# A change to a kernel

A Trainium2 kernel in raw Bass. Each change is traced through the code before it is run; then its result is given, and at the end why.

## The inputs

From the reference program:

~~~python
D_MODEL = 1024
BATCH = 1
SEQ = 256
DEPTH = 1
GDN_HEADS = 8
GDN_DK = 128
GDN_DV = 128
GDN_CONV = 4
CHUNK = 64
SC_WIDTH = D_MODEL
SC_CONV = 3
D_FF_RAW = (8 * D_MODEL + 2) // 3
D_FF = (D_FF_RAW + 255) // 256 * 256
EPS = 1e-6
N_MOD = 6
QK_W = GDN_HEADS * GDN_DK
V_W = GDN_HEADS * GDN_DV
QKV_W = 2 * QK_W + V_W
Q_OFF = 0
K_OFF = Q_OFF + QK_W
V_OFF = K_OFF + QK_W
Z_OFF = V_OFF + V_W
A_OFF = Z_OFF + V_W
BETA_OFF = A_OFF + GDN_HEADS
SCB_OFF = BETA_OFF + GDN_HEADS
SCC_OFF = SCB_OFF + SC_WIDTH
SCX_OFF = SCC_OFF + SC_WIDTH
GA_OFF = SCX_OFF + SC_WIDTH
GB_OFF = GA_OFF + D_MODEL
IN_COLS = GB_OFF + D_MODEL
DEPTH_2 = 2
N_MIXERS = 2
N_GLA = (DEPTH_2 + 1) // 2
N_MLA = DEPTH_2 // 2
GLA_HEADS = 4
GLA_DK = D_MODEL // 2 // GLA_HEADS
GLA_DV = D_MODEL // GLA_HEADS
GLA_GATE_RANK = 16
GLA_TAU = 16.0
GLA_CHUNK = 64
MLA_HEADS = 8
MLA_NOPE = 128
MLA_ROPE = 64
MLA_VDIM = 128
MLA_Q_RANK = 384
MLA_KV_RANK = 256
ROPE_THETA = 10000.0
Q_BLOCK = 128
def setup_inputs(seed=0):
    out = dict(first_inputs(seed))
    for name, value in second_inputs(seed + 1).items():
        if name != "x":
            out[name + "_2"] = value
    return out
def setup_inputs(seed=0):
    import zlib
    import numpy as np
    out = dict(_drawn_inputs(seed))
    spreads = {}
    factors = {'norm1_w': 5.473,
     'gdn_norm_w': 8.0,
     'norm2_w': 8.0,
     'norm_mix_2': 2.739,
     'norm_ffn_2': 3.241,
     'gla_g_out_2': 5.718,
     'mla_g_q_2': 8.0,
     'mla_g_kv_2': 8.0,
     'final_norm_2': 2.864}
    for name, (base, spread) in spreads.items():
        noise = np.random.default_rng([zlib.crc32(name.encode()), seed]).standard_normal(out[name].shape)
        drawn = base * np.exp(spread * noise) if base else spread * noise
        out[name] = jnp.asarray(drawn.astype(out[name].dtype))
    for name, factor in factors.items():
        out[name] = (out[name] * factor).astype(out[name].dtype)
    return out
~~~

## The kernel

This version passes the check below. Parts that the changes do not touch are left out, as marked.

~~~python
from contextlib import ExitStack
import numpy as np
import concourse.bass as bass
from concourse import mybir
F32 = mybir.dt.float32
I32 = mybir.dt.int32
ALU = mybir.AluOpType
ACT = mybir.ActivationFunctionType
AX_X = mybir.AxisListType.X
P = 128
EPS = 1e-6
CHUNK = 64
# ... lines 13 to 20 left out
class Stream:
    slots_filled = {}
    slot_user = {}
    blocks = 0
    def __init__(self, n, per, first, wide=1):
        cls = Stream
        self.n, self.per, self.wide = n, per, wide
        self.slots = [first + j * wide for j in range(per)]
        self.block0 = cls.blocks
        self.fill0, self.free = [], []
        for j, s in enumerate(self.slots):
            spans = range(s, s + wide)
            self.free.append(max(cls.slot_user.get(x, 0) for x in spans))
            self.fill0.append(cls.slots_filled.get(s, 0))
            cls.slots_filled[s] = self.fill0[-1] + n
            for x in spans:
                cls.slot_user[x] = self.block0 + (n - 1) * per + j + 1
        cls.blocks += n * per
        self.end = cls.blocks
    def landed(self, i, j):
        return 16 * self.fill0[j] + 16 * i + 16
    def done(self, i, j):
        return self.block0 + i * self.per + j + 1
def program(nc, a, out):
    x, c1, c2, pos = a["x"], a["c"], a["c_2"], a["positions_2"]
    SEQ, D = x.shape[1:]
    KB = D // P
    NT = SEQ // P
# ... lines 49 to 53 left out
    FB = DFF // P
# ... lines 55 to 58 left out
    H2 = 4
# ... lines 60 to 63 left out
    H3 = 8
    NOPE, ROPE = 128, 64
    QR, KVR = a["mla_w_q_up_2"].shape[1], a["mla_w_kv_up_2"].shape[1]
    QB, KVB = QR // P, KVR // P
    MLA_COLS = QR + KVR + ROPE
    ADA = 512
    T = SEQ
    ctx = ExitStack()
    with ctx:
        S = Signals(ctx, nc)
        def sb(name, shape, dt=F32):
            return ctx.enter_context(nc.sbuf_tensor(name, shape, dt))
        bank = [ctx.enter_context(nc.psum_tensor(f"bank{n}", [P, 512], F32)) for n in range(8)]
        ADA_BANK = bank[7]
        HALF = 9
        SLOT = KB * P
        ring = sb("ring", [P, 2 * HALF * SLOT])
        ada_w = sb("ada_w", [P, 2, KB // 2, ADA])
        ada_acc = sb("ada_acc", [P, ADA])
        xT = sb("xT", [P, KB, T])
        hT = sb("hT", [P, KB, T])
        big = sb("big", [P, 4 * KB, T])
        rstd = sb("rstd", [P, T])
        lnb = sb("lnb", [P, 2 * T])
        ident = sb("ident", [P, P])
# ... lines 89 to 99 left out
        mod = sb("mod", [P, 160])
        nscale = sb("nscale", [P, KB])
        cact = sb("cact", [P, 2 * KB])
        evac = sb("evac", [P, 4, T])
# ... lines 104 to 106 left out
        sq = big[:, 3 * KB:4 * KB, :]
# ... lines 108 to 126 left out
        def piece(shape):
            n = int(np.prod(shape))
            ap = scratch[:, taken[0]:taken[0] + n]
            taken[0] += n
            assert taken[0] <= SCRATCH, taken[0]
            if len(shape) == 2:
                ap = ap.rearrange("p (a b) -> p a b", a=shape[0])
            elif len(shape) == 3:
                ap = ap.rearrange("p (a b c) -> p a b c", a=shape[0], b=shape[1])
            elif len(shape) == 4:
                ap = ap.rearrange("p (a b c d) -> p a b c d", a=shape[0], b=shape[1], c=shape[2])
            return ap
# ... lines 139 to 175 left out
        DV2 = 2
# ... lines 177 to 200 left out
        lat = piece((NT, QR + KVR + ROPE))
        lat_sq = piece((QR,))
        lat_ss = piece((NT, 2))
        lat_ln = piece((NT, 2))
        lat_rn = piece((NT, 2))
        cqT = piece((QB, T))
        ckvT = piece((KVB, T))
# ... lines 208 to 214 stand in the diff
        neg3 = piece((3, P))
        sc3 = piece((2, 3 * P))
        p3 = piece((2, 3 * P))
# ... lines 218 to 221 left out
        pT3 = piece((2, 3 * P))
# ... lines 223 to 232 left out
        Stream.slots_filled, Stream.slot_user, Stream.blocks = {}, {}, 0
        st_h1 = Stream(H1, 9, 0)
        st_pb = Stream(1, 8, HALF)
        st_pa = Stream(KB // 2, 2, 0)
        st_o1 = Stream(KB // 4, 4, 4)
# ... lines 238 to 249 stand in the diff
            return ring[:, s * SLOT:s * SLOT + kb * n].rearrange("p (k n) -> p k n", k=kb)
        SPREAD1 = [4, 8, 14, 0, 12] + [2, 2] * (LEVELS - 1) + [2] + [2] * 6 + [0]
        SPREAD1[-1] = 9 * KB - sum(SPREAD1)
# ... lines 253 to 266 left out
        early = [ada_w[:, :].rearrange("p a k n -> p (a k) n")] + \
                [ring[:, s * SLOT:(s + 4) * SLOT].rearrange("p (k n) -> p k n", k=KB) for s in (HALF, HALF + 4)] + \
                [big[:, KB:3 * KB, :].rearrange("p b t -> p (b t)").rearrange("p (k n) -> p k n", k=KB)]
        acc_early = [ada_acc[:, :], LTm.rearrange("p a b c -> p (a b c)")[:, 0:ADA]]
        M_HEAD, M_PROJ = PRE, PRE + H1 - 1
# ... lines 272 to 277 stand in the diff
        @block.sync
        def _(sp):
            def load_ada(m, w, col):
                u = m - len(early) + 1
                for h in range(2):
                    sp.wait_ge(S("ada_used"), 2 * u + h - 1)
                    rows = w[:, h * D // 2:(h + 1) * D // 2, bass.ds(col, ADA)].rearrange("l (k p) n -> p (l k) n", p=P)
                    sp.dma_start(ada_w[:, h], rows).then_inc(S(f"ada_landed{h}"), 16)
            def load_block(st, i, j, src):
                sp.dma_start(src[0], src[1]).then_inc(S(f"landed{st.slots[j]}"), 16)
            def stream(st, src, extra=None, used=lambda j: j):
                for j in range(st.per):
                    if st.free[j]:
                        sp.wait_ge(S("gemm_done"), st.free[j])
                    load_block(st, 0, j, src(0, j))
                if extra:
                    extra(0)
                with sp.Fori(1, st.n) as i:
                    for j in range(st.per):
                        sp.wait_ge(S("gemm_done"), st.done(i - 1, used(j)))
# ... lines 298 to 303 stand in the diff
            sp.dma_start(crows[3 * KB:9 * KB, :], rows(a["b_ada"], 6 * KB)).then_inc(S("c_landed"), 16)
            sp.dma_start(xtok, x[0].rearrange("(n p) d -> p n d", p=P)).then_inc(S("x_landed"), 16)
            for m, dst in enumerate(early):
                sp.dma_start(dst, kview(a["w_ada"][0])[:, :, m * ADA:(m + 1) * ADA]).then_inc(S(f"early{m}"), 16)
            for n, table in enumerate(tables):
                for r, src in table:
                    sp.dma_start(vrows[r:r + src.shape[0], n, :], src).then_inc(S("rows_landed"), 16)
            sp.dma_start(wab[:, :, :], kview(w_in)[:, :, AB_OFF:AB_OFF + 2 * H1]).then_inc(S("rows_landed"), 16)
            sp.dma_start(head_rows[:, 0, :], a["gdn_dt_bias"].broadcast_to([P, H1])).then_inc(S("rows_landed"), 16)
            sp.dma_start(head_rows[:, 1, :], a["gdn_a_log"].broadcast_to([P, H1])).then_inc(S("rows_landed"), 16)
            sp.dma_start(pos_i[:, :], pos.rearrange("a (n p) -> (a n) p", p=P)).then_inc(S("rows_landed"), 16)
            wv = kview(w_in)
            def ada1(i):
# ... lines 317 to 324 stand in the diff
            wo = kview(a["w_o"][0])
            def ada3(i):
                load_ada(M_WO + i, a["ada_w_2"][bass.ds(i, 1)], 11 * ADA)
            stream(st_o1, lambda i, j: (slot(st_o1.slots[j]), wo[:, :, bass.ds(i * 4 * P + j * P, P)]), extra=ada3)
# ... lines 329 to 333 left out
            stream(st_d1, lambda i, j: (slot(st_d1.slots[j], FB), wd[:, :, bass.ds(i * 2 * P + j * P, P)]))
            wg = kview(a["gla_w_in_2"][0])
            sp.wait_ge(S("head_out"), H1)
            sp.dma_start(wglr, wg[:, :, R_OFF2 + D:R_OFF2 + D + RANK]).then_inc(S("glr_landed"), 16)
# ... lines 338 to 344 stand in the diff
                stream(st_d, lambda i, j: (slot(st_d.slots[j], FB), wd[:, :, bass.ds(i * 2 * P + j * P, P)]))
            ffn_stream(st_f2, st_d2, 0, lambda i: load_ada(M_FFN2 + i, a["ada_w_2"][1:2], i * ADA))
            sp.wait_ge(S("gemm_done"), st_lat.free[0])
            sp.dma_start(slot(HALF, KB, MLA_COLS), kview(a["mla_w_in_2"][0])).then_inc(S(f"landed{HALF}"), 16)
            wq, wkv = kview(a["mla_w_q_up_2"][0]), kview(a["mla_w_kv_up_2"][0])
            def head3_src(i, j):
                if j % 2 == 0:
                    n = NOPE + ROPE
                    return slot(st_h3.slots[j], QB, n), wq[:, :, bass.ds(i * 2 * n + j // 2 * n, n)]
                n = 2 * NOPE
# ... lines 355 to 361 stand in the diff
                sp.dma_start(out[0, n * P:(n + 1) * P, :], xtok[:, n, :]).then_inc(S("stored"), 16)
            sp.wait_ge(S("stored"), 16 * NT)
        @block.gpsimd
        def _(pool):
            pool.memset(ident[:, :], 1.0).then_inc(S("const"), 1)
# ... lines 367 to 377 left out
            for f in range(ROPE // 2):
                pool.memset(inv_freq[:, f:f + 1], float(np.float32(10000.0 ** (-2.0 * f / ROPE)))).then_inc(S("masks"), 1)
            pool.wait_ge(S("const"), 4)
            n = 4
            pool.affine_select(out=ident[:, :], in_=ident[:, :], compare_op=ALU.is_equal, fill=0.0, base=0,
                               pattern=[[-1, P]], channel_multiplier=1).then_inc(S("ident"), 1)
# ... lines 384 to 416 left out
        def _(pe):
# ... lines 418 to 424 left out
            def norm_sum(n):
                pe.wait_ge(S("norm_free"), n + 1)
                for f in range(KB):
                    pe.wait_ge(S("norm_sq"), KB * n + f + 1)
                    mm = pe.matmul(bank[6][:, 0:T], ones[:, :], sq[:, f, :], start=f == 0, stop=f == KB - 1)
                mm.then_inc(S("norm_sum"), 1)
            def block_product(st, i, j, acc, rhs, nacc, kb=KB, part=None, ready=None):
                w = slot(st.slots[j], kb)
                for k in part if part is not None else range(kb):
                    if k == 0:
                        pe.wait_ge(S(f"landed{st.slots[j]}"), st.landed(i, j))
                        pe.wait_ge(S("evacuated"), st.done(i, j) + 3 - nacc)
                    if ready and j == 0:
                        pe.wait_ge(S(ready[0]), ready[1] + k + 1)
                    mm = pe.matmul(acc[:, 0:T], w[:, k, :], rhs[:, k, :], start=k == 0, stop=k == kb - 1)
                    if k == kb - 1:
                        mm.then_inc(S("gemm_done"), 1)
            def stream(st, rhs, kb=KB, ready=None, step=None):
                with pe.Fori(0, st.n) as i:
                    for j in range(st.per):
                        if step and j == st.per - 1 and st.per > 2:
                            ada_sum(step + i)
# ... lines 447 to 452 stand in the diff
            pe.wait_ge(S("x_landed"), 16)
            for g in range(KB // 2):
                if g >= 2:
                    pe.wait_ge(S("x_copied"), g - 1)
                    pe.wait_ge(S("norm_sq"), 2 * (g - 1))
# ... lines 458 to 471 left out
            def gates_low():
                pe.wait_ge(S("pos"), 1)
                pe.matmul(bank[5][:, 0:NT], pos_f[:, :], ident[0:NT, 0:NT], start=True, stop=True, is_transpose=True).then_inc(S("pos_turned"), 1)
# ... lines 475 to 491 left out
            def head1(i, gemm, chain):
                at, step = [0], [0]
# ... lines 494 to 514 left out
                tok = [slice(t * P, (t + 1) * P) for t in range(NT)]
# ... lines 516 to 588 left out
            pe.wait_ge(S("evacuated"), st_pa.block0 + 3)
# ... lines 590 to 603 left out
            for h in range(H2):
                mm = pe.matmul(bank[4 + h // 2][:, h % 2 * T:(h % 2 + 1) * T], wgate[0:RANK, h * DK2:(h + 1) * DK2], glr[0:RANK, :],
                               start=True, stop=True)
            mm.then_inc(S("gates_done"), 1)
# ... lines 608 to 616 stand in the diff
                    return
                n = i
                tok = [slice(t * P, (t + 1) * P) for t in range(NT)]
                products(G2)
                pe.wait_ge(S("evacuated"), st_h2.done(i - 1, 3) + 3)
# ... lines 622 to 660 left out
                for d in range(DV2):
                    mm = pe.matmul(bank[4][:, 0:T], ones[:, :], sq_o[:, d, :], start=d == 0, stop=d == DV2 - 1)
                mm.then_inc(S("o2_sum"), 1)
            pe.wait_ge(S("evacuated"), st_h2.block0 + 3)
            head2(0, True, False)
            with pe.Fori(1, H2) as i:
# ... lines 667 to 674 stand in the diff
                stream(st_d, lambda j: big, FB, ready=("ffn_act", (n // 2 - 1) * FB))
            ffn(4, st_f2, st_d2, M_FFN2)
            norm_sum(5)
            pe.wait_ge(S("h_ready"), 6 * KB)
# ... lines 679 to 693 stand in the diff
                                   start=True, stop=True, is_transpose=True)
            mm.then_inc(S("lat_turned"), 1)
            pe.wait_ge(S("k_rot"), 4)
            for t in range(NT):
# ... lines 698 to 713 stand in the diff
                        mm = pe.matmul(bank[e][:, T:2 * T], wkv[e][:, k, 0:NOPE], ckvT[:, k, :], start=k == 0, stop=k == KVB - 1)
                    mm.then_inc(S("gemm_done"), 1)
                    for t in range(NT):
                        for k in range(KVB):
                            pe.matmul(bank[2 + e][:, tok[t]], ckvT[:, k, tok[t]], wkv[e][:, k, NOPE:2 * NOPE], start=k == 0, stop=k == KVB - 1)
                        for k in range(QB):
# ... lines 720 to 753 stand in the diff
            for n in range(NT):
                for g in range(KB // 4):
# ... lines 756 to 763 left out
        def _(act):
            def norm(n):
# ... lines 766 to 769 left out
                act.activation(lnb[:, 0:T], bank[6][:, 0:T], ACT.Ln, bias=eps_col[:, 0:1], scale=1.0 / D).then_inc(S("norm_free"), 1)
                act.wait_ge(S("norm_free"), n + 2)
                act.activation(rstd[:, :], lnb[:, 0:T], ACT.Exp, scale=-0.5).then_inc(S("rstd"), 1)
            def shift(n, dst, col):
                for f in range(KB):
                    act.wait_ge(S("h_scaled"), KB * n + f + 2)
                    act.activation(dst[:, f, :], dst[:, f, :], ACT.Identity, bias=mod[:, col + f:col + f + 1])\
                       .then_inc(S("h_ready"), 1)
# ... lines 778 to 784 stand in the diff
            act.sem_inc(S("norm_free"), 1)
            act.wait_ge(S("c_turned"), 1)
            act.activation(cact[:, :], bank[2][:, 0:2 * KB], ACT.Silu).then_inc(S("c_ready"), 1)
            act.activation(n1_cols[:, :], bank[2][:, 2 * KB:3 * KB], ACT.Copy).then_inc(S("c_ready"), 1)
            act.activation(bias_cols[:, 0:6 * KB], bank[2][:, 3 * KB:9 * KB], ACT.Copy).then_inc(S("c_ready"), 1)
            for g in range(KB // 2):
                act.wait_ge(S("turned"), g + 1)
                xf = xT[:, 2 * g:2 * g + 2, :]
                act.activation(xf.rearrange("p a b -> p (a b)"), bank[g % 2][:, :], ACT.Copy).then_inc(S("x_copied"), 1)
                for f in range(2):
                    act.activation(sq[:, 2 * g + f, :], bank[g % 2][:, f * T:(f + 1) * T], ACT.Square).then_inc(S("norm_sq"), 1)
            norm(0)
            act.wait_ge(S("cols_turned"), 1)
            for n, dst in enumerate((bias_cols[:, 6 * KB:], vec_cols[:, :], conv_cols[:, :])):
                act.activation(dst, bank[2 + n][:, 0:table_rows[n]], ACT.Copy).then_inc(S("cols_ready"), 1)
            act.wait_ge(S("mod_ready"), 3)
            shift(0, hT, 0)
            dests = ([qkv_pad[:, b, PAD:PAD + T] for b in range(3)] + [None, scb, scc, scx_pad[:, TAPS2 - 1:TAPS2 - 1 + T]])
            def part(tile, i):
                return tile[:, i, :] if isinstance(i, int) else tile[:, bass.ds(i, 1), :]
            def copy_out1(i, j):
                first = isinstance(i, int) and i == 0
                if j < 3:
                    if not first:
                        act.wait_ge(S("conv"), 12 * i)
                    dst = dests[j]
                elif j == 3:
                    dst = part(oall, i)
                elif j < 7:
                    if not first:
                        act.wait_ge(S("short"), 5 * i)
                    dst = dests[j]
                else:
                    dst = part(gates, i + (j - 7) * KB)
# ... lines 819 to 853 left out
            def head1(i, gemm, chain):
                at = [0]
# ... lines 856 to 899 left out
                act.activation(onrm, bank[6][:, 0:T], ACT.Square).then_inc(S("o_sq"), 1)
                copies(len(SPREAD1) - 1)
                act.wait_ge(S("o_sum"), n)
                act.activation(o_ln, bank[5][:, 0:T], ACT.Ln, bias=eps_col[:, 0:1], scale=1.0 / P).then_inc(S("o_rn"), 1)
                act.wait_ge(S("o_rn"), 2 * n)
                act.activation(o_rn, o_ln, ACT.Exp, scale=-0.5).then_inc(S("o_rn"), 1)
            act.wait_ge(S("padded"), 3)
            with act.Fori(1, H1) as i:
                head1(i, True, True)
            head1(H1, False, True)
            def out_blocks(st, sem, base, per, gate):
                with act.Fori(0, st.n) as i:
# ... lines 912 to 917 stand in the diff
                    copy_out(st_pa, i, j, evac[:, j, :], 2)
            out_blocks(st_o1, "o_added", 0, 4, 2)
            norm(1)
            shift(1, hT, 3 * KB)
            with act.Fori(0, st_f1.n) as i:
# ... lines 923 to 928 left out
            for f in range(KB):
                act.wait_ge(S("h_ready"), 2 * KB + f + 1)
                act.activation(sq[:, f, :], xT[:, f, :], ACT.Square).then_inc(S("norm_sq"), 1)
# ... lines 932 to 934 left out
            act.activation(glr[0:RANK, :], bank[3][0:RANK, 0:T], ACT.Copy).then_inc(S("gate_act"), 1)
# ... lines 936 to 945 left out
            def copy_out2(i, j):
                first = isinstance(i, int) and i == 0
                if j < 2:
                    dst = big[:, 2 * i + j, :] if isinstance(i, int) else big[:, bass.ds(2 * i + j, 1), :]
                else:
# ... lines 951 to 955 left out
                    dst = qkv2[:, {2: 2, 3: 3, 4: 0, 5: 1}[j], :]
                copy_out(st_h2, i, j, dst, 3, scale=float(DK2) ** -0.5 if j == 4 else 1.0)
            def head2(i, gemm, chain):
                at = [0]
# ... lines 960 to 974 left out
                act.activation(v_tok.rearrange("p t d -> p (t d)"), bank[3][:, :], ACT.Copy).then_inc(S("tok2"), 1)
                act.wait_ge(S("kd_turned"), n)
                act.activation(kd_tok.rearrange("p t d -> p (t d)"), bank[4][:, 0:NT * P], ACT.Copy).then_inc(S("tok2"), 1)
                copies(5)
                act.wait_ge(S("o2_done"), n)
                act.activation(sq_o.rearrange("p d t -> p (d t)"), bank[5][:, :], ACT.Square).then_inc(S("o2_sq"), 1)
                copies(6)
                act.wait_ge(S("o2_sum"), n)
                act.activation(lnb[:, 0:T], bank[4][:, 0:T], ACT.Ln, bias=eps_col[:, 0:1], scale=1.0 / (DV2 * P)).then_inc(S("o2_rn"), 1)
                act.wait_ge(S("o2_rn"), 2 * n - 1)
                act.activation(lnb[:, T:2 * T], lnb[:, 0:T], ACT.Exp, scale=-0.5).then_inc(S("o2_rn"), 1)
# ... lines 986 to 989 left out
            def ffn(n, st_f, st_d, shift_sec):
                norm(n)
                shift(n, hT, shift_sec * KB)
                base = (n // 2 - 1) * FB
                with act.Fori(0, st_f.n) as i:
                    for j in range(4):
# ... lines 996 to 1058 stand in the diff
                act.wait_ge(S("turned"), KB // 2 + m + 1)
                n, g = divmod(m, KB // 4)
                act.activation(xtok[:, n, g * 512:(g + 1) * 512], bank[m % 2][:, :], ACT.Copy).then_inc(S("y_copied"), 1)
        @block.vector
        def _(dve):
            def ada_mac(m, c0, ks=range(KB)):
# ... lines 1065 to 1067 left out
                for k in ks:
# ... lines 1069 to 1075 left out
                    if k == 0:
                        if not (pre and m < 2):
                            dve.wait_ge(S("ada_sum"), m - 1 if pre and m < len(early) else m)
                        dve.tensor_scalar(acc, w, cact[:, c0:c0 + 1], None, ALU.mult).then_inc(S("ada_mac"), 1)
# ... lines 1080 to 1087 left out
                dve.tensor_tensor(mod[:, bass.ds(col, 4)], ADA_BANK[:, 0:4], bias_cols[:, bass.ds(col, 4)], ALU.add).then_inc(S("mod_ready"), 1)
# ... lines 1089 to 1100 left out
            dve.sem_inc(S("mod_ready"), 1)
# ... lines 1102 to 1104 left out
            dve.sem_inc(S("o_added"), 4)
# ... lines 1106 to 1166 left out
            def part(tile, i):
# ... lines 1168 to 1293 left out
            with dve.Fori(0, st_pa.n) as i:
                ada_mac(M_PROJ + i, 0)
                for j in range(2):
                    dve.wait_ge(S("evacuated"), st_pa.done(i, j) + 3)
                    mix = hT[:, bass.ds(2 * i + j, 1), :]
                    dve.tensor_tensor(evac[:, j, :], evac[:, j, :], gates[:, bass.ds(2 * i + j, 1), :], ALU.mult).then_inc(S("gated"), 1)
                    dve.wait_ge(S("gated"), 2 * i + j + 2)
                    dve.tensor_tensor(mix, mix, evac[:, j, :], ALU.add).then_inc(S("mix_ready"), 1)
                    dve.wait_ge(S("mix_ready"), 2 * i + j + 1)
                    dve.sem_inc(S("mixed"), 1)
                ada_bias(M_PROJ + i, 4 * i + 6 * KB)
            def add_blocks(st, per, sem, first, step=None):
                with dve.Fori(0, st.n) as i:
                    if step:
                        ada_mac(step[0] + i, step[1] * KB)
                    for j in range(per):
                        dve.wait_ge(S("evacuated"), st.done(i, j) + 3)
                        xf = xT[:, bass.ds(per * i + j, 1), :]
                        dve.tensor_tensor(xf, xf, evac[:, j, :], ALU.add).then_inc(S(sem), 1)
                        dve.wait_ge(S(sem), first + per * i + j + 1)
# ... lines 1314 to 1319 stand in the diff
                        ada_mac(step[0] + i, step[1] * KB)
                    for q in range(2):
                        dve.wait_ge(S("evacuated"), st.done(i, 2 * q + 1) + 3)
                        dve.tensor_tensor(big[:, bass.ds(2 * i + q, 1), :], evac[:, 2 * q, :], evac[:, 2 * q + 1, :], ALU.mult).then_inc(S("ffn_act"), 1)
                        dve.wait_ge(S("ffn_act"), first + 2 * i + q + 1)
                        dve.sem_inc(S("ffn_free"), 1)
# ... lines 1326 to 1354 left out
            def head2(i):
# ... lines 1356 to 1398 left out
                for ch in range(1, NCH - 1):
# ... lines 1400 to 1402 left out
                    last = cum[:, (ch + 1) * CHUNK - 1:(ch + 1) * CHUNK]
# ... lines 1404 to 1412 left out
                dve.tensor_tensor(r, r, on2, ALU.mult).then_inc(S("head2_out"), 1)
            with dve.Fori(1, H2) as i:
                head2(i)
            head2(H2)
            def ffn(n, st_f, st_d, step=None):
                norm_scale(n, *norm_cols(n))
# ... lines 1419 to 1425 stand in the diff
            for q in (0, 2):
                dve.tensor_scalar(neg3[:, q, :], causal_q[:, :], 1.0, 1e30, ALU.subtract, ALU.mult).then_inc(S("neg3"), 1)
            dve.memset(neg3[:, 1, :], 0.0).then_inc(S("neg3"), 1)
            def rotate(dst, src, tmp, sem, base, name):
                v = src.rearrange("p t (f two) -> p t f two", two=2)
                for q, (part_, table) in enumerate(((0, cos_t), (1, sin_t), (0, sin_t), (1, cos_t))):
                    dve.tensor_tensor(tmp[:, q], v[:, :, :, part_], table[:, :, :], ALU.mult).then_inc(S(name), 1)
                dve.wait_ge(S(name), base + 4)
                dve.tensor_tensor(dst[:, :, 0:ROPE // 2], tmp[:, 0], tmp[:, 1], ALU.subtract).then_inc(S(sem), 1)
                dve.tensor_tensor(dst[:, :, ROPE // 2:ROPE], tmp[:, 2], tmp[:, 3], ALU.add).then_inc(S(sem), 1)
            dve.wait_ge(S("k_raw"), NT)
            dve.wait_ge(S("rotary"), 2)
            for e in range(2):
# ... lines 1439 to 1452 stand in the diff
                    dve.wait_ge(S("mx3"), 4 * i + 2 * e + 2)
                    dve.tensor_scalar(nm3[:, e, :], mx3[:, e, :], -SCALE3, None, ALU.mult).then_inc(S("nm3"), 1)
                for e in range(2):
                    dve.wait_ge(S("exp3"), 4 * i + 2 * e + 2)
                    dve.reciprocal(inv3[:, e, :], sum3[:, e, :]).then_inc(S("inv3"), 1)
                    dve.wait_ge(S("inv3"), 2 * i + e + 1)
# ... lines 1459 to 1465 stand in the diff
                dve.scalar_tensor_tensor(hT[:, f, :], xT[:, f, :], vec_cols[:, V_FIN + f:V_FIN + f + 1], rstd[:, :], ALU.mult, ALU.mult)\
                   .then_inc(S("h_scaled"), 1)
# ... lines 1468 to 1481 left out
~~~

## The check

Each version is built for the chip and then run in the instruction-level simulator with its race detector on. The run must end, and the outputs must be finite and agree with the reference within bounds. A version can fail by a data race, a semaphore race, a deadlock, NaN or inf, wrong values, a read of memory that it has not written, or a refusal by the build. The simulator fills memory that was never written with NaN and refuses most reads of bytes that still belong to an earlier tile.

## Change 1, to the kernel above

~~~diff
--- before.py
+++ after.py
@@ -208,7 +208,8 @@
         krT = piece((T,))
         k_rot = piece((NT, 2, ROPE))
         qkT = piece((2, 2, T))
-        vr = piece((2, NT * (NOPE + ROPE)))
+        vr = piece((2, T))
+        q_raw = piece((2, NT, ROPE))
         q_rot = piece((NT, 2, ROPE))
         rot_u = piece((2, 4, NT, ROPE // 2))
         qrT = piece((T,))
@@ -238,12 +239,12 @@
         st_f1 = Stream(FB // 2, 4, HALF)
         st_d1 = Stream(KB // 2, 2, 0, wide=3)
         st_h2 = Stream(H2, 6, HALF)
-        st_o2 = Stream(KB // 4, 4, 0)
+        st_o2 = Stream(1, KB, 0)
         st_f2 = Stream(FB // 2, 4, HALF)
         st_d2 = Stream(KB // 2, 2, 0, wide=3)
         st_lat = Stream(1, 1, HALF, wide=6)
         st_h3 = Stream(H3 // 2, 4, 0)
-        st_o3 = Stream(KB // 4, 4, HALF)
+        st_o3 = Stream(1, KB, HALF)
         st_f3 = Stream(FB // 2, 4, 0)
         st_d3 = Stream(KB // 2, 2, HALF, wide=3)
         def slot(s, kb=KB, n=P):
@@ -272,6 +273,8 @@
         M_WO = M_PROJ + st_pa.n
         M_FFN1 = M_WO + st_o1.n
         M_FFN2 = M_FFN1 + st_f1.n
+        OUT2 = bank[0:3] + [ADA_BANK]
+        OUT3 = bank[0:4]
         eps_col = sb("eps_col", [P, 1])
         causal_q = sb("causal_q", [P, P])
         block = ctx.enter_context(nc.Block())
@@ -298,6 +301,11 @@
                         load_block(st, i, j, src(i, j))
                         if extra and j == (st.per - 1) // 2:
                             extra(i)
+            def load_all(st, w):
+                for j in range(st.per):
+                    if st.free[j]:
+                        sp.wait_ge(S("gemm_done"), st.free[j])
+                    load_block(st, 0, j, (slot(st.slots[j]), w[:, :, j * P:(j + 1) * P]))
             sp.dma_start(crows[0:KB, :], rows(c1, KB)).then_inc(S("c_landed"), 16)
             sp.dma_start(crows[KB:2 * KB, :], rows(c2, KB)).then_inc(S("c_landed"), 16)
             sp.dma_start(crows[2 * KB:3 * KB, :], rows(a["norm1_w"], KB)).then_inc(S("c_landed"), 16)
@@ -317,8 +325,7 @@
                 load_ada(PRE - 1 + i, a["w_ada"], (PRE - 1) * ADA + i * ADA)
             stream(st_h1, lambda i, j: (slot(st_h1.slots[j]), wv[:, :, bass.ds(i * P + head_cols[j], P)]), extra=ada1)
             wa, wb = kview(a["w_gdn_proj"][0]), kview(a["w_sc_out"][0])
-            for j in range(st_pb.per):
-                load_block(st_pb, 0, j, (slot(st_pb.slots[j]), wb[:, :, j * P:(j + 1) * P]))
+            load_all(st_pb, wb)
             def ada2(i):
                 load_ada(M_PROJ + i, a["w_ada_f"].rearrange("(l k) n -> l k n", l=1), i * ADA)
             stream(st_pa, lambda i, j: (slot(st_pa.slots[j]), wa[:, :, bass.ds(i * 2 * P + j * P, P)]), extra=ada2)
@@ -338,7 +345,7 @@
             sp.dma_start(wgate[0:RANK, :], a["gla_w_gate_2"][0]).then_inc(S("glr_landed"), 16)
             stream(st_h2, lambda i, j: (slot(st_h2.slots[j]), wg[:, :, bass.ds(i * (P * head_cols2[j][1]) + head_cols2[j][0], P)]))
             wo2 = kview(a["gla_w_out_2"][0])
-            stream(st_o2, lambda i, j: (slot(st_o2.slots[j]), wo2[:, :, bass.ds(i * 4 * P + j * P, P)]))
+            load_all(st_o2, wo2)
             def ffn_stream(st_f, st_d, layer, extra=None):
                 wf, wd = kview(a["ffn_w_in_2"][layer]), kview(a["ffn_w_out_2"][layer])
                 stream(st_f, lambda i, j: (slot(st_f.slots[j]), wf[:, :, bass.ds(i * 2 * P + (j // 2) * P + (j % 2) * DFF, P)]), extra)
@@ -355,7 +362,7 @@
                 return slot(st_h3.slots[j], KVB, n), wkv[:, :, bass.ds(i * 2 * n + j // 2 * n, n)]
             stream(st_h3, head3_src, used=lambda j: j | 1)
             wo3 = kview(a["mla_w_out_2"][0])
-            stream(st_o3, lambda i, j: (slot(st_o3.slots[j]), wo3[:, :, bass.ds(i * 4 * P + j * P, P)]))
+            load_all(st_o3, wo3)
             ffn_stream(st_f3, st_d3, 1)
             for n in range(NT):
                 sp.wait_ge(S("y_copied"), (n + 1) * KB // 4)
@@ -447,6 +454,13 @@
                         block_product(st, i, j, bank[j % 2], rhs(j), 2, kb, ready=ready)
                     if step and st.per == 2:
                         ada_sum(step + i)
+            def out_part(st, accs, j, k, rhs):
+                if k == 0:
+                    pe.wait_ge(S(f"landed{st.slots[j]}"), st.landed(0, j))
+                mm = pe.matmul(accs[j // 2][:, j % 2 * T:(j % 2 + 1) * T], slot(st.slots[j])[:, k, :], rhs[:, k, :],
+                               start=k == 0 and j % 2 == 0, stop=k == KB - 1, skip_group_check=True)
+                if k == KB - 1:
+                    mm.then_inc(S("gemm_done"), 1)
             pe.wait_ge(S("ident"), 1)
             pe.wait_ge(S("c_landed"), 64)
             pe.matmul(bank[2][:, 0:9 * KB], crows[:, :], ident[0:9 * KB, 0:9 * KB], start=True, stop=True, is_transpose=True).then_inc(S("c_turned"), 1)
@@ -608,9 +622,18 @@
             def head2(i, gemm, chain):
                 at = [0]
                 def products(n):
-                    for _ in range(n if gemm else 0):
-                        j, k = divmod(at[0], KB)
-                        block_product(st_h2, i, j, bank[j % 3], hT, 3, part=[k])
+                    for _ in range(n):
+                        if gemm:
+                            j, k = divmod(at[0], KB)
+                            block_product(st_h2, i, j, bank[j % 3], hT, 3, part=[k])
+                        else:
+                            j, k = divmod(at[0], KB - DV2)
+                            if at[0] == 0:
+                                pe.wait_ge(S("head2_out"), H2 - 1)
+                                pe.wait_ge(S("evacuated"), st_h2.end + 3)
+                                pe.wait_ge(S("mod_ready"), M_FFN2 + 1)
+                            if j < KB:
+                                out_part(st_o2, OUT2, j, k, big)
                         at[0] += 1
                 if not chain:
                     products(6 * KB)
@@ -667,8 +690,9 @@
                 head2(i, True, True)
             head2(H2, False, True)
             pe.wait_ge(S("head2_out"), H2)
-            pe.wait_ge(S("evacuated"), st_o2.block0 + 3)
-            stream(st_o2, lambda j: big)
+            for j in range(KB):
+                for k in range(KB - DV2, KB):
+                    out_part(st_o2, OUT2, j, k, big)
             def ffn(n, st_f, st_d, step=None):
                 norm_sum(n)
                 stream(st_f, lambda j: hT, ready=("h_ready", n * KB), step=step)
@@ -679,15 +703,17 @@
             pe.wait_ge(S(f"landed{HALF}"), st_lat.landed(0, 0))
             pe.wait_ge(S("evacuated"), st_lat.block0 + 3)
             wl = slot(HALF, KB, MLA_COLS)
-            for t in range(NT):
-                for c0, c1_, b in ((0, QR, 2 * t), (QR, MLA_COLS, 2 * t + 1)):
+            for q, (c0, c1_) in enumerate(((0, QR), (QR, MLA_COLS))):
+                for t in range(NT):
                     for k in range(KB):
-                        mm = pe.matmul(bank[b][:, 0:c1_ - c0], hT[:, k, t * P:(t + 1) * P], wl[:, k, c0:c1_], start=k == 0, stop=k == KB - 1)
-            mm.then_inc(S("gemm_done"), 1)
-            pe.wait_ge(S("lat_scaled"), 2 * NT)
+                        mm = pe.matmul(bank[2 * t + q][:, 0:c1_ - c0], hT[:, k, t * P:(t + 1) * P], wl[:, k, c0:c1_], start=k == 0, stop=k == KB - 1)
+                    mm.then_inc(S("gemm_done") if q and t == NT - 1 else S("lat_done"), 1)
+            pe.wait_ge(S("lat_scaled"), NT)
             for t in range(NT):
                 for k in range(QB):
-                    pe.matmul(bank[4 + t][:, k * P:(k + 1) * P], lat[:, t, k * P:(k + 1) * P], ident[:, :], start=True, stop=True, is_transpose=True)
+                    mm = pe.matmul(bank[4 + t][:, k * P:(k + 1) * P], lat[:, t, k * P:(k + 1) * P], ident[:, :], start=True, stop=True, is_transpose=True)
+            mm.then_inc(S("lat_turned"), 1)
+            pe.wait_ge(S("lat_scaled"), 2 * NT)
             for t in range(NT):
                 for k in range(KVB):
                     mm = pe.matmul(bank[6][:, (2 * t + k) * P:(2 * t + k + 1) * P], lat[:, t, QR + k * P:QR + (k + 1) * P], ident[:, :],
@@ -698,16 +724,17 @@
                 mm = pe.matmul(ADA_BANK[:, t * P:(t + 1) * P], k_rot[:, t].rearrange("p e f -> p (e f)"), ident[:, :],
                                start=True, stop=True, is_transpose=True)
             mm.then_inc(S("lat_turned"), 1)
-            pe.wait_ge(S("latT"), 2 * QB + 2 * KVB + 1)
-            with pe.Fori(0, st_h3.n) as i:
-                tok = [slice(t * P, (t + 1) * P) for t in range(NT)]
+            pe.wait_ge(S("latT"), NT * (QB + KVB) + 1)
+            tok = [slice(t * P, (t + 1) * P) for t in range(NT)]
+            copied3 = st_h3.block0 + 3
+            def project(i):
                 wq = [slot(st_h3.slots[2 * e], QB, NOPE + ROPE) for e in range(2)]
                 wkv = [slot(st_h3.slots[2 * e + 1], KVB, 2 * NOPE) for e in range(2)]
                 for e in range(2):
                     pe.wait_ge(S(f"landed{st_h3.slots[2 * e]}"), st_h3.landed(i, 2 * e))
                     pe.wait_ge(S(f"landed{st_h3.slots[2 * e + 1]}"), st_h3.landed(i, 2 * e + 1))
                     if e == 0:
-                        pe.wait_ge(S("free3"), i + 1)
+                        pe.wait_ge(S("evacuated"), copied3 + 4 * i)
                     for k in range(QB):
                         pe.matmul(bank[e][:, 0:T], wq[e][:, k, 0:NOPE], cqT[:, k, :], start=k == 0, stop=k == QB - 1)
                     for k in range(KVB):
@@ -720,34 +747,54 @@
                             mm = pe.matmul(bank[2 + e][:, T + t * ROPE:T + (t + 1) * ROPE], cqT[:, k, tok[t]], wq[e][:, k, NOPE:NOPE + ROPE],
                                            start=k == 0, stop=k == QB - 1)
                     mm.then_inc(S("gemm_done"), 1)
+            def turn_queries(i):
                 pe.wait_ge(S("q_rot"), 4 * i + 4)
                 for t in range(NT):
                     mm = pe.matmul(bank[4][:, tok[t]], q_rot[:, t].rearrange("p e f -> p (e f)"), ident[:, :],
                                    start=True, stop=True, is_transpose=True)
                 mm.then_inc(S("qr_turned"), 1)
+            def scores(i):
+                pe.wait_ge(S("qrT"), i + 1)
                 for e in range(2):
                     half = slice(e * ROPE, (e + 1) * ROPE)
-                    if e == 0:
-                        pe.wait_ge(S("qrT"), i + 1)
                     for t in range(NT):
                         cols = slice(t * P, 3 * P if t else P)
                         keys = slice(0, (t + 1) * P)
                         pe.matmul(bank[5 + e][:, cols], qkT[:, e, 0, tok[t]], qkT[:, e, 1, keys], start=True, stop=False)
                         mm = pe.matmul(bank[5 + e][:, cols], qrT[half, tok[t]], krT[half, keys], start=False, stop=True)
                     mm.then_inc(S("score3"), 1)
+            def values(i):
                 for e in range(2):
                     pe.wait_ge(S("p3"), 4 * i + 2 * e + 2)
                     for q in range(3):
-                        mm = pe.matmul(bank[e][:, q * P:(q + 1) * P], p3[:, e, q * P:(q + 1) * P], ident[:, :], start=True, stop=True, is_transpose=True)
+                        mm = pe.matmul(bank[5 + e][:, q * P:(q + 1) * P], p3[:, e, q * P:(q + 1) * P], ident[:, :], start=True, stop=True, is_transpose=True)
                     mm.then_inc(S("p3_turned"), 1)
                 for e in range(2):
                     pe.wait_ge(S("pT3"), 2 * i + e + 1)
-                    pe.matmul(bank[2 + e][:, 0:T], vr[:, e, 0:P], pT3[:, e, 0:T], start=True, stop=False, skip_group_check=True)
-                    pe.matmul(bank[2 + e][:, P:T], vr[:, e, P:2 * P], pT3[:, e, T:T + P], start=False, stop=True, skip_group_check=True)\
-                      .then_inc(S("o3_done"), 1)
+                    if e == 0:
+                        pe.wait_ge(S("evacuated"), copied3 + 4 * i + 4)
+                    pe.matmul(ADA_BANK[:, e * T:(e + 1) * T], vr[:, e, 0:P], pT3[:, e, 0:T], start=e == 0, stop=False, skip_group_check=True)
+                    mm = pe.matmul(ADA_BANK[:, e * T + P:(e + 1) * T], vr[:, e, P:2 * P], pT3[:, e, T:T + P], start=False, stop=True, skip_group_check=True)
+                mm.then_inc(S("o3_done"), 1)
+            project(0)
+            turn_queries(0)
+            with pe.Fori(0, st_h3.n - 1) as i:
+                scores(i)
+                project(i + 1)
+                values(i)
+                turn_queries(i + 1)
+            last = st_h3.n - 1
+            scores(last)
+            pe.wait_ge(S("o3"), H3 - 2)
+            pe.wait_ge(S("evacuated"), st_o3.block0 + 3)
+            for j in range(KB):
+                for k in range(H3 - 2):
+                    out_part(st_o3, OUT3, j, k, big)
+            values(last)
             pe.wait_ge(S("o3"), H3)
-            pe.wait_ge(S("evacuated"), st_o3.block0 + 3)
-            stream(st_o3, lambda j: big)
+            for j in range(KB):
+                for k in range(H3 - 2, H3):
+                    out_part(st_o3, OUT3, j, k, big)
             ffn(6, st_f3, st_d3)
             norm_sum(7)
             pe.wait_ge(S("h_scaled"), 8 * KB + 1)
@@ -778,7 +825,6 @@
             def copy_out(st, i, j, dst, nacc, func=ACT.Copy, scale=1.0, bank_of=None):
                 act.wait_ge(S("gemm_done"), st.done(i, j))
                 return act.activation(dst, bank[(j % nacc)][:, 0:T], func, scale=scale).then_inc(S("evacuated"), 1)
-            act.sem_inc(S("free3"), 1)
             act.sem_inc(S("o_rn"), 1)
             act.sem_inc(S("lat_sq"), 1)
             act.sem_inc(S("evacuated"), 3)
@@ -912,6 +958,12 @@
                     for j in range(per):
                         act.wait_ge(S(sem), base + per * i + j + 1)
                         copy_out(st, i, j, evac[:, j, :], 2, scale=mod[:, bass.ds(per * i + gate * KB + j, 1)])
+            def out_pairs(st, accs, base, gate):
+                for j in range(KB):
+                    act.wait_ge(S("o_added"), base + j + 1)
+                    act.wait_ge(S("gemm_done"), st.done(0, j | 1))
+                    act.activation(evac[:, j % 4, :], accs[j // 2][:, j % 2 * T:(j % 2 + 1) * T], ACT.Copy,
+                                   scale=mod[:, gate * KB + j:gate * KB + j + 1]).then_inc(S("evacuated"), 1)
             with act.Fori(0, st_pa.n) as i:
                 for j in range(2):
                     act.wait_ge(S("mixed"), 2 * i + j + 1)
@@ -996,63 +1048,79 @@
                         act.wait_ge(S("ffn_free"), base + 2 * i + j // 2 + 1)
                         copy_out(st_f, i, j, evac[:, j, :], 2, func=ACT.Silu if j % 2 == 0 else ACT.Copy)
                 out_blocks(st_d, "d_added", (n // 2 - 1) * KB, 2, shift_sec + 2)
-            out_blocks(st_o2, "o_added", KB, 4, 10)
+            out_pairs(st_o2, OUT2, KB, 10)
             ffn(4, st_f2, st_d2, 11)
             norm(5)
             shift(5, hT, 14 * KB)
-            act.wait_ge(S("gemm_done"), st_lat.end)
-            for t in range(NT):
-                for q, (b, n) in enumerate(((2 * t, QR), (2 * t + 1, KVR))):
-                    act.wait_ge(S("lat_sq"), 2 * t + q + 1)
-                    act.activation(lat_sq[:, 0:n], bank[b][:, 0:n], ACT.Square, accum_out=lat_ss[:, t, q:q + 1]).then_inc(S("lat_sq"), 1)
-            act.wait_ge(S("lat_sq"), 2 * NT + 1)
-            for q, n in enumerate((QR, KVR)):
+            for q, (c0, n) in enumerate(((0, QR), (QR, KVR))):
+                for t in range(NT):
+                    if q and t == NT - 1:
+                        act.wait_ge(S("gemm_done"), st_lat.end)
+                    else:
+                        act.wait_ge(S("lat_done"), 2 * q + t + 1)
+                    if q:
+                        act.activation(lat[:, t, QR + KVR:MLA_COLS], bank[2 * t + 1][:, KVR:KVR + ROPE], ACT.Copy).then_inc(S("k_raw"), 1)
+                    act.wait_ge(S("lat_sq"), 2 * q + t + 1)
+                    act.activation(lat_sq[:, 0:n], bank[2 * t + q][:, 0:n], ACT.Square, accum_out=lat_ss[:, t, q:q + 1]).then_inc(S("lat_sq"), 1)
+                act.wait_ge(S("lat_sq"), 2 * q + NT + 1)
                 act.activation(lat_ln[:, :, q], lat_ss[:, :, q], ACT.Ln, bias=eps_col[:, 0:1], scale=1.0 / n).then_inc(S("lat_rn"), 1)
-            act.wait_ge(S("lat_rn"), 2)
-            act.activation(lat_rn, lat_ln, ACT.Exp, scale=-0.5).then_inc(S("lat_rn"), 1)
-            act.wait_ge(S("lat_rn"), 3)
-            for t in range(NT):
-                act.activation(lat[:, t, 0:QR], bank[2 * t][:, 0:QR], ACT.Copy, scale=lat_rn[:, t, 0:1]).then_inc(S("lat_scaled"), 1)
-                act.activation(lat[:, t, QR:QR + KVR], bank[2 * t + 1][:, 0:KVR], ACT.Copy, scale=lat_rn[:, t, 1:2]).then_inc(S("lat_scaled"), 1)
-            for t in range(NT):
-                act.activation(lat[:, t, QR + KVR:MLA_COLS], bank[2 * t + 1][:, KVR:KVR + ROPE], ACT.Copy).then_inc(S("k_raw"), 1)
+                act.wait_ge(S("lat_rn"), 2 * q + 1)
+                act.activation(lat_rn[:, :, q], lat_ln[:, :, q], ACT.Exp, scale=-0.5).then_inc(S("lat_rn"), 1)
+                act.wait_ge(S("lat_rn"), 2 * q + 2)
+                for t in range(NT):
+                    act.activation(lat[:, t, c0:c0 + n], bank[2 * t + q][:, 0:n], ACT.Copy, scale=lat_rn[:, t, q:q + 1]).then_inc(S("lat_scaled"), 1)
+            act.wait_ge(S("lat_scaled"), 2 * NT)
+            act.wait_ge(S("k_raw"), NT)
+            act.sem_inc(S("evacuated"), 1)
             act.wait_ge(S("lat_turned"), 1)
             for t in range(NT):
                 for k in range(QB):
                     act.activation(cqT[:, k, t * P:(t + 1) * P], bank[4 + t][:, k * P:(k + 1) * P], ACT.Copy, scale=vec_cols[:, V_GQ + k:V_GQ + k + 1])\
                        .then_inc(S("latT"), 1)
+            act.wait_ge(S("lat_turned"), 2)
+            for t in range(NT):
                 for k in range(KVB):
                     act.activation(ckvT[:, k, t * P:(t + 1) * P], bank[6][:, (2 * t + k) * P:(2 * t + k + 1) * P], ACT.Copy,
                                    scale=vec_cols[:, V_GKV + k:V_GKV + k + 1]).then_inc(S("latT"), 1)
-            act.wait_ge(S("lat_turned"), 2)
+            act.wait_ge(S("lat_turned"), 3)
             act.activation(krT, ADA_BANK[:, 0:T], ACT.Copy).then_inc(S("latT"), 1)
-            act.wait_ge(S("k_raw"), NT)
-            act.wait_ge(S("lat_scaled"), 2 * NT)
-            act.sem_inc(S("evacuated"), 1)
             SCALE3 = float(NOPE + ROPE) ** -0.5
-            with act.Fori(0, st_h3.n) as i:
+            def copy_queries(i):
                 for e in range(2):
                     act.wait_ge(S("gemm_done"), st_h3.done(i, 2 * e))
                     act.activation(qkT[:, e].rearrange("p a t -> p (a t)"), bank[e][:, :], ACT.Copy).then_inc(S("evacuated"), 1)
                     act.wait_ge(S("gemm_done"), st_h3.done(i, 2 * e + 1))
-                    act.activation(vr[:, e, :], bank[2 + e][:, 0:NT * (NOPE + ROPE)], ACT.Copy).then_inc(S("evacuated"), 1)
+                    act.activation(q_raw[:, e].rearrange("p t f -> p (t f)"), bank[2 + e][:, T:T + NT * ROPE], ACT.Copy).then_inc(S("q_raw"), 1)
+            def copy_values(i):
+                for e in range(2):
+                    act.activation(vr[:, e, :], bank[2 + e][:, 0:T], ACT.Copy).then_inc(S("evacuated"), 1)
                 act.wait_ge(S("qr_turned"), i + 1)
                 act.activation(qrT, bank[4][:, 0:T], ACT.Copy).then_inc(S("qrT"), 1)
+            def softmax(i):
                 for e in range(2):
                     for t in range(NT):
                         act.wait_ge(S("nm3"), 2 * i + e + 1)
                         cols = slice(t * P, 3 * P if t else P)
                         act.activation(p3[:, e, cols], sc3[:, e, cols], ACT.Exp, bias=nm3[:, e, t:t + 1], scale=SCALE3,
                                        accum_out=sum3[:, e, t:t + 1]).then_inc(S("exp3"), 1)
+            def attended(i):
                 for e in range(2):
                     act.wait_ge(S("p3_turned"), 2 * i + e + 1)
-                    act.activation(pT3[:, e, :], bank[e][:, 0:3 * P], ACT.Copy).then_inc(S("pT3"), 1)
+                    act.activation(pT3[:, e, :], bank[5 + e][:, 0:3 * P], ACT.Copy).then_inc(S("pT3"), 1)
+                act.wait_ge(S("o3_done"), i + 1)
                 for e in range(2):
-                    act.wait_ge(S("o3_done"), 2 * i + e + 1)
-                    act.activation(big[:, bass.ds(2 * i + e, 1), :], bank[2 + e][:, 0:T], ACT.Copy).then_inc(S("o3"), 1)
-                act.wait_ge(S("o3"), 2 * i + 2)
-                act.sem_inc(S("free3"), 1)
-            out_blocks(st_o3, "o_added", 2 * KB, 4, 16)
+                    dst = big[:, 2 * i + e, :] if isinstance(i, int) else big[:, bass.ds(2 * i + e, 1), :]
+                    act.activation(dst, ADA_BANK[:, e * T:(e + 1) * T], ACT.Copy).then_inc(S("o3"), 1)
+            copy_queries(0)
+            copy_values(0)
+            with act.Fori(0, st_h3.n - 1) as i:
+                softmax(i)
+                copy_queries(i + 1)
+                attended(i)
+                copy_values(i + 1)
+            softmax(st_h3.n - 1)
+            attended(st_h3.n - 1)
+            out_pairs(st_o3, OUT3, 2 * KB, 16)
             ffn(6, st_f3, st_d3, 17)
             norm(7)
             for m in range(NT * KB // 4):
@@ -1314,6 +1382,12 @@
                         dve.tensor_tensor(sq[:, bass.ds(per * i + j, 1), :], xf, xf, ALU.mult).then_inc(S("norm_sq"), 1)
                     if step:
                         ada_bias(step[0] + i, step[2] + i * step[3])
+            def add_pairs(st, first):
+                for j in range(KB):
+                    dve.wait_ge(S("evacuated"), st.done(0, j) + 3)
+                    dve.tensor_tensor(xT[:, j, :], xT[:, j, :], evac[:, j % 4, :], ALU.add).then_inc(S("o_added"), 1)
+                    dve.wait_ge(S("o_added"), first + j + 1)
+                    dve.tensor_tensor(sq[:, j, :], xT[:, j, :], xT[:, j, :], ALU.mult).then_inc(S("norm_sq"), 1)
             def ffn_act(st, first, step=None):
                 with dve.Fori(0, st.n) as i:
                     if step:
@@ -1419,7 +1493,7 @@
                 norm_apply(n, hT)
                 ffn_act(st_f, (n // 2 - 1) * FB, step)
                 add_blocks(st_d, 2, "d_added", 2 + (n // 2 - 1) * KB)
-            add_blocks(st_o2, 4, "o_added", 4 + KB)
+            add_pairs(st_o2, 4 + KB)
             ffn(4, st_f2, st_d2, (M_FFN2, 1, 14 * KB, 4))
             norm_scale(5, *norm_cols(5))
             norm_apply(5, hT)
@@ -1439,14 +1513,14 @@
                 rotate(k_rot[:, :, e], lat[:, :, QR + KVR:MLA_COLS], rot_u[:, e], "k_rot", 4 * e, "k_rot_t")
             dve.wait_ge(S("neg3"), 3)
             SCALE3 = float(NOPE + ROPE) ** -0.5
-            with dve.Fori(0, st_h3.n) as i:
+            def rotate_queries(i):
                 for e in range(2):
-                    dve.wait_ge(S("evacuated"), st_h3.done(i, 2 * e + 1) + 3)
-                    rotate(q_rot[:, :, e], vr[:, e, NT * NOPE:].rearrange("p (t f) -> p t f", t=NT), rot_u[:, e], "q_rot", 8 * i + 4 * e, "q_rot_t")
+                    dve.wait_ge(S("q_raw"), 2 * i + e + 1)
+                    rotate(q_rot[:, :, e], q_raw[:, e], rot_u[:, e], "q_rot", 8 * i + 4 * e, "q_rot_t")
+            def softmax(i):
                 for e in range(2):
                     dve.wait_ge(S("score3"), 2 * i + e + 1)
                     dve.tensor_tensor(sc3[:, e, :], bank[5 + e][:, 0:3 * P], neg3.rearrange("p a b -> p (a b)"), ALU.add).then_inc(S("sc3"), 1)
-                for e in range(2):
                     dve.wait_ge(S("sc3"), 2 * i + e + 1)
                     for t in range(NT):
                         dve.tensor_reduce(mx3[:, e, t:t + 1], sc3[:, e, (t * P):(3 * P if t else P)], AX_X, ALU.max).then_inc(S("mx3"), 1)
@@ -1459,7 +1533,12 @@
                     for t in range(NT):
                         cols = slice(t * P, 3 * P if t else P)
                         dve.tensor_scalar(p3[:, e, cols], p3[:, e, cols], inv3[:, e, t:t + 1], None, ALU.mult).then_inc(S("p3"), 1)
-            add_blocks(st_o3, 4, "o_added", 4 + 2 * KB)
+            rotate_queries(0)
+            with dve.Fori(0, st_h3.n - 1) as i:
+                softmax(i)
+                rotate_queries(i + 1)
+            softmax(st_h3.n - 1)
+            add_pairs(st_o3, 4 + 2 * KB)
             ffn(6, st_f3, st_d3)
             dve.wait_ge(S("rstd"), 8)
             for f in range(KB):
~~~

### Trace

1. Hunks in order.
- `vr` shrinks to (2,T), and `q_raw` (2,NT,ROPE) is added.
- `st_o2` and `st_o3` become Stream(1,8,·).
- `OUT2` is banks 0,1,2,7; `OUT3` is banks 0..3.
- SP gains `load_all`, used for pb, o2 and o3.
- PE gains `out_part`. Head2's non-gemm `products` issue o2 parts, and the k=6,7 parts follow later.
- The latent products run q-outer with `lat_done`; `lat_turned` is now three increments.
- h3 splits into `project`, `turn_queries`, `scores`, `values`, software-pipelined. `free3` goes; banks 5, 6 and 7 take the transposed p and the attention output.
- ACT gains `out_pairs`, a q-outer latent norm and split h3 functions.
- DVE gains `add_pairs`, `rotate_queries` and `softmax`.

2. Space. The old `vr` is 2*384 = 768 words. The new pair is 512 + 256 = 768, so later offsets stay put.

3. Streams. `st_o2` has 8 blocks, as 2*4 had, so later `block0` values hold. Slots 0..7: the spans of `st_d1` (0..5) and of earlier users are covered by `free[j]`. `st_o3` takes slots 9..16; 9..14 wait for the `st_lat` block. `fill0` is kept per slot and `landed(0,j)` = 16*fill0+16, matching one load per slot. For pb, `free` is 0, so no wait appears and none was there.

4. Does `products` in head2(H2) reach every part? A gemm head needs 6*8 = 48 calls; the new path has 8*6 = 48 pairs (j,k), k 0..5. The remainder loop supplies k=6,7. Each j gives one `gemm_done`, in order 0..7.

5. Are the operands ready there? At the first part PE waits `head2_out` >= 3, so heads 0..2 (big 0..5) are final; `evacuated` >= `st_h2.end+3` frees banks 0..2; `mod_ready` >= M_FFN2+1 matches the initial 1 plus M_FFN2 biases, so DVE has read bank 7. All three depend only on head2(3) or earlier work, already issued by PE, so no cycle. The chain's own banks are partly in left-out lines; printed ones are 3, 4 and 5.

6. Accumulation bits. j=0 k=0 has start=True, clearing bank bits; j=1 k=0 has start=False on columns 256..511. The Trainium skill's PSUM page says a matmul without `first_mm` overwrites where the bit is clear. Later k accumulate in both halves, and no further start touches that bank. ACT waits `done(0, j|1)`, so both halves are complete before the bank is read.

7. `out_pairs` against `add_pairs`. After o1, `o_added` is 12. For j=0 ACT waits 9, for j=3 it waits 12, for j=4 it waits 13, which is the add of j=0 that read evac[0]. j=7 waits 16, the add of j=3. DVE waits `evacuated` for its block, then 13+j before squaring. For o3 the base is 16 against 20, the same spacing. ffn(4) follows norm_sum, fed by these squares, so banks 0, 1 and 7 are then free.

8. Latents. PE order: bank 0, bank 2, bank 1, bank 3, with `lat_done` 1,2,3 and then `gemm_done`. ACT waits 1, 2, 3, then `st_lat.end`. `lat_sq` starts at 1: waits 1,2, then 3; for q=1, 3,4, then 5. `lat_rn`: Ln gives 1, Exp 2, Ln 3, Exp 4, with waits 1,2,3,4. `lat_scaled` reaches 2 before the q transposes into banks 4,5 and 4 before bank 6. `lat_turned` 1,2,3 match the three copy groups. `latT` totals 6+4+1 = 11 = NT*(3+2)+1. ACT's extra `evacuated` brings the count to `copied3`.

9. h3 first trip. `project(0)` waits `copied3`, met. ACT copies qk0, q_raw0, qk1, q_raw1, v0, v1: four `evacuated`. DVE waits `q_raw` 1,2; `q_rot` reaches 4; PE turns into bank 4; ACT copies qrT after `qr_turned` 1; `scores(0)` waits `qrT` 1. No circular wait.

10. Middle trip, i=1. `project(2)` waits `copied3+8`, supplied by copy_values(1). Could copy_queries(2) overwrite `qkT` under scores(1)? It waits for gemm_done of project(2), issued after scores(1), and matmuls complete in order. Could it overwrite `q_raw` under rotate_queries(1)? ACT has passed `nm3` of trip 1, after that rotation on DVE. `vr` is rewritten after `o3_done` 2. `q_rot` is rewritten after softmax(1) saw `score3`, which follows turn_queries(1).

11. Are banks 5 and 6 safe with scores and transposes sharing them? values(i) for e waits `p3` >= 4i+2e+2, after DVE's read of the scores. scores(i+1) waits `qrT` i+2, which ACT issues after both `pT3` copies. Bank 4 is rewritten only after scores(i) waited `qrT` i+1.

12. Bank 7. e=0 starts and clears the bank; e=1 starts with False in columns 256..511 and overwrites, then both add the second key tile. values(i+1) waits `pT3` 2i+3, behind the `o3` copies of trip i in ACT's strict FIFO. ACT reads only after `o3_done` i+1, set by the last matmul. The evacuation wait `copied3+4i+4` covers `vr`.

13. Softmax counts. sc3 2i+e+1, mx3 4i+2e+2, nm3 2i+e+1, exp3 4i+2e+2: merging the loops leaves them intact. sc3 is rewritten after exp3 was waited. ACT rewrites p3 only after nm3 of the next trip, which follows values(i).

14. Last trip. scores(3), `o3` >= 6 from attended(2), `evacuated` >= `st_o3.block0+3` = copied3+16 after copy_values(3). Parts k 0..5 read big 0..5 into banks 0..3 while DVE uses 5 and 6. SP has loaded slots 9..16, with stream(st_h3) finishing on trip-2 `gemm_done`. values(3), `o3` 8, then k=6,7. No wait points backwards.

15. Weighing. Every counter balances and each reused buffer has an ordering wait. The riskiest new access is the early o2 accumulation into bank 7 beside the last head; `pe.wait_ge(S("mod_ready"), M_FFN2 + 1)` closes the ada side, while the chain's unseen bank use leaves some doubt. The forecast is a pass.

Verdict before the run: it passes the check (chance of passing: 87 in 100).

### Result

The version failed with a data race.

~~~text
RaceCondition: Single-core race (core 0)
WRITE(ring) without proper synchronization with prior op READ(ring) which is PE instruction #3130, but this WRITE is only synchronized with PE instructions through #3122. The current op is SDMA packets on HWDGE queue of SP (qSPDynamicHW) engines 0,1,2,3,4,5,6,7,8,9,10,11,12,13,14,15 (#358 on engine 0).
Prior Instruction I-2607 :  PE Matmult out=[dt.float32@bank2_set+320:[[512, 128], [1, 64]]] in=[dt.float32@ring_set+128:[[18432, 128], [1, 64]], dt.float32@scratch_set+1932:[[12034, 128], [1, 128]]] start_tensor_calc=True stop_tensor_calc=False tile_size=(128, 128) tile_position=(0, 0) 
Current Instruction I-667 :  SP DMACopy wait:S[gemm_done]>=246 out=[dt.float32@ring_set:[[18432, 128], [128, 8], [1, 128]]] in=[dt.float32@in_ffn_w_in_2_set+5767168:[[5632, 128], [720896, 8], [1, 128]]] queue=qSPDynamicHW mode=Copy oob_is_err=True cce_op=AluOpType.bypass single_packet=False ant_dge_precooked=True  update:S[landed0]+=16
~~~

## Trying a fix

The DMA writes `ring` slot 0 for `st_f3` once `gemm_done` reaches 246. PE #3130 still reads that slot at column 128 (the rope part of `wq[0]`) into `bank2` at 320, in `project(3)`. `st_h3.block0` is 233, so 246 is `done(3, 0)`, signalled by PE #3122 after the nope products; the rope products end at 247. `Stream` records j + 1 for every slot and misses `used=lambda j: j | 1`. The change exposed this: the old `stream(st_o3, ...)` made SP wait on `st_o3` blocks first, while `load_all(st_o3, wo3)` lets SP run ahead. Slot 2 has the same slip: it waits for 248 and needs 249. One wait for `st_h3.end`, 249, before `st_f3` covers both slots; no other printed stream releases a slot under a partner's count.

~~~diff
--- before.py
+++ after.py
@@ -364,4 +364,5 @@
             wo3 = kview(a["mla_w_out_2"][0])
             load_all(st_o3, wo3)
+            sp.wait_ge(S("gemm_done"), st_h3.end)
             ffn_stream(st_f3, st_d3, 1)
             for n in range(NT):
~~~

At 249 both rope groups of `project(3)` have finished, so slots 0 to 3 are free for `st_f3`. PE reaches 249 from `st_h3` loads already issued, so the wait closes no cycle, and no count or space changes. The risk is a later fault that the stop hid, in the last scores, the `OUT3` parts or `out_pairs`; their counts balance, and the `st_o2` twin ran before the stop. Chance of passing: 88 in 100.

The patched version passed the check.

The run confirms that waiting for `st_h3.end` ends the reported race, and the check found no later fault behind it; the patched version was not run on a chip. The patch cures both even slots and keeps the change, with a little more order than needed: slots 0 and 1 could be loaded at 247, beside the second head's products, but now wait for 249. The other place to mend is the `slot_user` record in `Stream`, which could apply the `used` rule.

## Why change 1 failed

A slot may be reloaded only after a wait that its last read must have finished to satisfy, through that read's own increment or one ordered after it; the rule comes from the code and the message. Before the change, the second trip of `stream(st_o3, ...)` made SP wait for at least 250 before reaching f3, which hid the early release. On a chip nothing orders the DMA write after those reads either. The Trainium skill gives HWDGE about 0.6 µs to first byte, which is delay, not ordering. Whether the outputs would come out wrong was not shown, since the run stopped at the race.

The trace in hindsight. Step 14 stopped short: "SP has loaded slots 9..16, with stream(st_h3) finishing on trip-2 `gemm_done`" is true as written. It ended there and did not follow SP into `ffn_stream(st_f3, st_d3, 1)`, whose loads now come straight after `load_all(st_o3, wo3)`. Step 3 checked where the new streams' slots came from, but not who takes slots 0..3 after h3. Neither tested whether `free[j]` names the last reader for the stream that follows h3 in those slots.

The printed `used=lambda j: j | 1` on h3 says that an even slot outlives its own block; setting it beside `self.block0 + (n - 1) * per + j + 1` shows the gap. Listing the waits that `stream(st_o3, ...)` lost would have shown it exposed. Step 15's "each reused buffer has an ordering wait" was therefore false for ring slots 0 and 2; the patched version supplies that wait. The recounts of steps 7, 8 and 14's `evacuated` value hold.

To carry over. When a change takes waits off an issuing queue, as when a streamed load becomes a load-all, list those semaphore waits, and check each later load on that queue against the slot's true last reader. A stream with a custom `used` needs the same rule in the release count it hands to the next stream, or another wait ahead of that load that covers the last read, as the patch has.
